# A change to a kernel

A Trainium2 kernel in Tile. Each change is traced through the code before it is run; then its result is given, and at the end why.

## The inputs

From the reference program:

~~~python
D_MODEL = 1024
BATCH = 1
SEQ = 512
DEPTH = 1
SSD_EXPAND = 2
D_SSD = SSD_EXPAND * D_MODEL
SSD_HEADDIM = 64
SSD_HEADS = D_SSD // SSD_HEADDIM
SSD_GROUPS = 8
SSD_STATE = 128
SSD_CONV = 4
SSD_CHUNK = 128
D_XBC = D_SSD + 2 * SSD_GROUPS * SSD_STATE
POOL_WINDOWS = (2, 4, 8, 16)
POOL_GROUPS = len(POOL_WINDOWS)
D_POOL = D_MODEL
POOL_GDIM = D_POOL // POOL_GROUPS
N_BRANCHES = 2
SPLIT_OFFSETS = (D_SSD, D_SSD + D_XBC, D_SSD + D_XBC + SSD_HEADS, D_SSD + D_XBC + SSD_HEADS + D_POOL)
D_IN_PROJ = D_SSD + D_XBC + SSD_HEADS + D_POOL + N_BRANCHES * D_MODEL
N_EXPERTS = 64
TOP_K = 8
N_EXPERT_GROUPS = 8
EXPERTS_PER_GROUP = N_EXPERTS // N_EXPERT_GROUPS
TOPK_GROUPS = 4
D_EXPERT = 256
D_SHARED = 256
ROUTED_SCALE = 2.5
MOE_BLOCK = 128
N_ADA = 6
EPS = 1e-6
kernel_name = 'hybrid_ssd_pool_moe_block'
~~~

## The kernel

This version passes the check below. Parts that the changes do not touch are left out, as marked.

~~~python
from contextlib import ExitStack
import numpy as np
import concourse.bass as bass
import concourse.bacc as bacc
import concourse.tile as tile
from concourse import mybir
from concourse.bass_utils import run_bass_kernel_spmd
from concourse.masks import make_identity
from concourse._compat import with_exitstack
F32 = mybir.dt.float32
F32R = mybir.dt.float32r
BF16 = mybir.dt.bfloat16
# ... lines 13 to 15 left out
AX = mybir.AxisListType
PSUM = bass.MemoryType.PSUM
DRAM = bass.MemoryType.DRAM
P = 128
T = 512
NT = 4
D = 1024
NK = 8
H = 32
G = 8
E = 64
EPS = 1e-6
OFF_Z, OFF_X, OFF_B, OFF_C, OFF_DT, OFF_XP, OFF_G = 0, 2048, 4096, 5120, 6144, 6176, 7200
WINDOWS = (2, 4, 8, 16)
class Ctx:
    pass
def split(k, raw, h, l):
    nc = k.nc
    nc.scalar.copy(h, raw)
    nc.vector.tensor_sub(l, raw, h.bitcast(F32))
def load_unit(k, pairs, n=2048):
    nc = k.nc
    raw = k.raw.tile([P, 2048], F32, name="raw", tag="raw")[:, :n]
    for view, src in pairs:
        nc.sync.dma_start(view(raw), src)
    h = k.hp.tile([P, 2048], F32R, name="wh", tag="wh")[:, :n]
    l = k.lp.tile([P, 2048], F32R, name="wl", tag="wl")[:, :n]
    split(k, raw, h, l)
    return h, l
def mm3(k, out, sh, sl, mh, ml, first, last):
    nc = k.nc
    nc.tensor.matmul(out, sh, mh, start=first, stop=False)
    nc.tensor.matmul(out, sh, ml, start=False, stop=False)
    nc.tensor.matmul(out, sl, mh, start=False, stop=last)
def rsqrt_mean(k, out, ss, n):
    nc = k.nc
    nc.gpsimd.tensor_scalar(out, ss, 1.0 / n, EPS, op0=ALU.mult, op1=ALU.add)
    nc.gpsimd.tensor_tensor(out, out, k.mhalf[:, :out.shape[1]], op=ALU.pow)
def constants(k):
    nc, cp, a = k.nc, k.const, k.a
    k.ident = cp.tile([P, P], F32, name="ident")
    make_identity(nc, k.ident)
# ... lines 58 to 62 left out
    nc.gpsimd.affine_select(k.triU, k.ones, pattern=[[1, P]], compare_op=ALU.is_ge, fill=0.0, base=0, channel_multiplier=-1)
    k.sufL = cp.tile([P, P], F32, name="sufL")
    nc.gpsimd.affine_select(k.sufL, k.ones, pattern=[[-1, P]], compare_op=ALU.is_gt, fill=0.0, base=0, channel_multiplier=1)
# ... lines 66 to 75 left out
    nc.gpsimd.iota(rec, pattern=[[1, 16]], base=1, channel_multiplier=0, allow_small_or_imprecise_dtypes=True)
    k.rec = cp.tile([P, 16], F32, name="recip")
    nc.vector.reciprocal(k.rec, rec)
    def rowb(src, n, name):
        t = cp.tile([P, n], F32, name=name)
        nc.gpsimd.dma_start(t, src.partition_broadcast(P))
        return t
    k.g1 = cp.tile([P, 8], F32, name="g1")
    with nc.allow_non_contiguous_dma(reason="small per-channel parameters"):
        nc.gpsimd.dma_start(k.g1, a.b_ada[0, 2048:3072].rearrange("(b p) -> p b", p=P))
    k.dtb = rowb(a.dt_bias[0], H, "dtb")
    k.negA = rowb(a.A_log[0], H, "negA")
    k.dsk = rowb(a.D_skip[0], H, "dsk")
def conv_params(k, pool, ps):
# ... lines 90 to 93 left out
    nc.tensor.transpose(t[:, :P], cwr, k.ident)
# ... lines 95 to 98 left out
    nc.tensor.transpose(t[:, :32], cbr, k.ident[:32, :32])
    nc.vector.tensor_copy(k.cb, t[:, :32])
def ada_acc(k, acc, u):
    nc = k.nc
    w = k.raw.tile([P, 2048], F32, name="raw", tag="raw")
    wv = w.rearrange("p (k f) -> p k f", k=NK)
    nc.sync.dma_start(wv, k.a.w_ada[0].rearrange("(p k) f -> p k f", k=NK)[:, :, u * 256:(u + 1) * 256])
    nc.vector.tensor_scalar(acc, wv[:, 0, :], k.cact[:, 0:1], None, op0=ALU.mult)
    for i in range(1, NK):
        nc.vector.scalar_tensor_tensor(acc, wv[:, i, :], k.cact[:, i:i + 1], acc, op0=ALU.mult, op1=ALU.add)
def ada_row(k, u):
# ... lines 110 to 112 left out
    if u < 12:
        ps = k.tr.tile([P, 512], F32, name="tr", tag="tr")
        for i in range(2):
            nc.tensor.matmul(ps[:, i:i + 1], acc[:, i * P:(i + 1) * P], k.ones[:, 0:1], start=True, stop=True)
        c = slice((u - 8) * 2, (u - 8) * 2 + 2)
        nc.vector.tensor_add(k.g1[:, c], ps[:, :2], k.g1[:, c])
# ... lines 119 to 121 left out
    ps = k.tr.tile([P, 512], F32, name="tr", tag="tr")
# ... lines 123 to 125 left out
    nc.gpsimd.dma_start(k.modrow[:, (u - 8) * 256:(u - 7) * 256], row)
def z_tile(k, t, h, l, zs, n):
    nc = k.nc
    ps = k.mm.tile([P, 512], F32, name="mm", tag="mm")
    ts_ = slice(t * P, (t + 1) * P)
    for kk in range(NK):
        mm3(k, ps[:, :n], k.uh[:, kk, ts_], k.ul[:, kk, ts_], h[:, kk, :], l[:, kk, :], kk == 0, kk == NK - 1)
# ... lines 133 to 135 left out
def prologue(k, pool):
# ... lines 137 to 146 left out
    for t in range(NT):
        x = pool.tile([P, D], F32, name="xin", bufs=4)
        nc.scalar.dma_start(x, a.x[0, t * P:(t + 1) * P, :])
        xs.append(x)
    constants(k)
    conv_params(k, pool, k.tr)
    ss = pool.tile([P, NT], F32, name="pss")
    inv = pool.tile([P, NT], F32, name="pinv")
    xT = pool.tile([P, NK, T], F32, name="xT")
    sq = pool.tile([P, D], F32, name="psq")
    for t in range(NT):
        nc.scalar.activation(sq, xs[t], AF.Square, accum_out=ss[:, t:t + 1])
        rsqrt_mean(k, inv[:, t:t + 1], ss[:, t:t + 1], D)
        nc.vector.tensor_scalar(xs[t], xs[t], inv[:, t:t + 1], None, op0=ALU.mult)
        xv = xs[t].rearrange("p (q k) -> p k q", k=NK)
        for hf in range(2):
            ps = k.tr.tile([P, 512], F32, name="tr", tag="tr")
            for q in range(4):
                nc.tensor.transpose(ps[:, q * P:(q + 1) * P], xv[:, hf * 4 + q, :], k.ident)
            nc.scalar.copy(xT[:, hf * 4:hf * 4 + 4, t * P:(t + 1) * P], ps.rearrange("p (q t) -> p q t", q=4))
# ... lines 167 to 171 left out
    for s in range(2):
        for kk in range(NK):
            nc.tensor.matmul(cols[:, s * NK + kk:s * NK + kk + 1], accv[:, s, kk, :], k.ones[:, 0:1], start=True, stop=True)
# ... lines 175 to 177 left out
    nc.vector.scalar_tensor_tensor(acol, mod[:, 8:16], 1.0, gcol, op0=ALU.add, op1=ALU.mult)
    for kk in range(NK):
        uf = pool.tile([P, T], F32, name="uf", bufs=2)
        nc.vector.tensor_scalar(uf, xT[:, kk, :], acol[:, kk:kk + 1], mod[:, kk:kk + 1], op0=ALU.mult, op1=ALU.add)
        split(k, uf, k.uh[:, kk, :], k.ul[:, kk, :])
# ... lines 183 to 188 left out
    split(k, z0, z0h, z0l)
    k.zs0 = k.zp.tile([P, NT, 256], F32, name="zs", tag="zs")
# ... lines 191 to 195 left out
    nc.vector.scalar_tensor_tensor(e, v, -1.0, v, op0=ALU.mult, op1=ALU.min)
    nc.scalar.activation(e, e, AF.Exp)
    w = pool.tile([P, n], F32, name="spw")
    nc.vector.tensor_scalar(w, e, 2.0, None, op0=ALU.add)
    nc.vector.reciprocal(w, w)
# ... lines 201 to 204 left out
    nc.vector.tensor_scalar(s, w2, 2.0 / 17, 2.0 / 15, op0=ALU.mult, op1=ALU.add)
    for d in (13, 11, 9, 7, 5, 3, 1):
        nc.vector.tensor_mul(s, s, w2)
        nc.vector.tensor_scalar(s, s, 2.0 / d, None, op0=ALU.add)
    nc.vector.tensor_mul(s, s, w)
    nc.vector.scalar_tensor_tensor(v, v, 0.0, s, op0=ALU.max, op1=ALU.add)
    nc.scalar.activation(k.negA, k.negA, AF.Exp)
    av = pool.tile([P, NT, H], F32, name="av")
    nc.vector.scalar_tensor_tensor(av, k.dt, -1.0, k.negA[:, None, :].to_broadcast([P, NT, H]), op0=ALU.mult, op1=ALU.mult)
# ... lines 214 to 217 left out
    ps = k.tr.tile([P, 512], F32, name="tr", tag="tr")
# ... lines 219 to 222 left out
def conv_block(k, ps, blk, out):
    nc = k.nc
    cv = k.wk.tile([P, T], F32, name="cv", bufs=2)
    nc.scalar.activation(cv, ps, AF.Identity, bias=k.cb[:, blk:blk + 1], scale=k.cw[:, 96 + blk:97 + blk])
    for sft in (1, 2, 3):
        j = 3 - sft
        nc.vector.scalar_tensor_tensor(cv[:, sft:], ps[:, :T - sft], k.cw[:, j * 32 + blk:j * 32 + blk + 1], cv[:, sft:],
                                       op0=ALU.mult, op1=ALU.add)
    nc.scalar.activation(out, cv, AF.Silu)
def project_T(k, wh, wl, sl):
    ps = k.mm.tile([P, 512], F32, name="mm", tag="mm")
    for kk in range(NK):
        mm3(k, ps, wh[:, kk, sl], wl[:, kk, sl], k.uh[:, kk, :], k.ul[:, kk, :], kk == 0, kk == NK - 1)
# ... lines 236 to 247 left out
def branch_out(k, wrows, yh, yl, acc, first):
    nc = k.nc
    vj = lambda t: t.rearrange("p (j d) -> p j d", j=2)
    wh, wl = load_unit(k, [(vj, wrows.rearrange("(p j) d -> p j d", j=2))])
    wh, wl = vj(wh), vj(wl)
    for db in range(8):
        ps = k.mm.tile([P, 512], F32, name="mm", tag="mm")
        for j in range(2):
            sl = slice(db * P, (db + 1) * P)
            mm3(k, ps, wh[:, j, sl], wl[:, j, sl], yh[:, j, :], yl[:, j, :], j == 0, j == 1)
        if first:
            nc.scalar.copy(acc[:, db, :], ps)
# ... lines 260 to 263 left out
def ssd_project(k, g, r):
    nc, wk = k.nc, k.wk
    xh, xl = w_in_unit(k, OFF_X + g * 256)
    bh, bl = w_in_unit2(k, OFF_B + g * 128, OFF_C + g * 128)
    r.xsT = wk.tile([P, 2, T], F32, name="xsT", bufs=2)
    for m in range(2):
        conv_block(k, project_T(k, xh, xl, slice(m * P, (m + 1) * P)), 2 * g + m, r.xsT[:, m, :])
# ... lines 271 to 273 left out
    conv_block(k, project_T(k, bh, bl, slice(0, P)), 16 + g, r.BT)
    yield
    conv_block(k, project_T(k, bh, bl, slice(P, 2 * P)), 24 + g, r.CT)
# ... lines 277 to 279 left out
    else:
        zh, zl = w_in_unit(k, OFF_Z + g * 256)
        r.zs = k.zp.tile([P, NT, 256], F32, name="zs", tag="zs")
# ... lines 283 to 286 left out
def ssd_scan(k, g, r):
    nc, wk = k.nc, k.wk
    h4 = slice(4 * g, 4 * g + 4)
# ... lines 290 to 293 left out
    for hf in range(2):
        ps = k.tr.tile([P, 512], F32, name="tr", tag="tr")
        for q in range(2):
            t = hf * 2 + q
            for m in range(2):
                nc.tensor.transpose(ps[:, q * 256 + m * P:q * 256 + (m + 1) * P], xsT[:, m, t * P:(t + 1) * P], k.ident)
        pv = ps.rearrange("p (t h d) -> p t h d", t=2, h=4)
        th = slice(hf * 2, hf * 2 + 2)
        nc.vector.tensor_mul(xdt[:, th], pv, k.dt[:, th, h4, None].to_broadcast([P, 2, 4, 64]))
        nc.scalar.copy(xsr[:, th], pv)
    nc.gpsimd.tensor_mul(xdec, xdt[:, 0:3], k.dec[:, 0:3, h4, None].to_broadcast([P, 3, 4, 64]))
    nc.gpsimd.tensor_mul(xsr, xsr, k.dsk[:, None, h4, None].to_broadcast([P, NT, 4, 64]))
    yield
    Bt = wk.tile([P, 3, P], F32, name="Bt")
    ps = k.tr.tile([P, 512], F32, name="tr", tag="tr")
    for c in range(3):
        nc.tensor.transpose(ps[:, c * P:(c + 1) * P], BT[:, c * P:(c + 1) * P], k.ident)
    nc.scalar.copy(Bt.rearrange("p c n -> p (c n)"), ps[:, :3 * P])
    cbm = wk.tile([P, NT, P], F32, name="cbm")
    ps = k.tr.tile([P, 512], F32, name="tr", tag="tr")
    for c in range(NT):
        nc.tensor.matmul(ps[:, c * P:(c + 1) * P], BT[:, c * P:(c + 1) * P], CT[:, c * P:(c + 1) * P], start=True, stop=True)
    nc.vector.tensor_mul(cbm, ps.rearrange("p (c l) -> p c l", c=NT), k.triU[:, None, :].to_broadcast([P, NT, P]))
    yield
    Lts = []
    tri = k.triU[:, None, :].to_broadcast([P, 4, P])
    def decay(c):
        mh = wk.tile([P, 4, P], F32R, name="movh", bufs=1)
        ml = wk.tile([P, 4, P], F32R, name="movl", bufs=1)
        nc.vector.tensor_mul(mh, tri, k.ah[:, c, h4, None].to_broadcast([P, 4, P]))
        nc.vector.tensor_mul(ml, tri, k.al[:, c, h4, None].to_broadcast([P, 4, P]))
        ps = k.sd.tile([P, 512], F32, name="sd", tag="sd")
# ... lines 326 to 329 left out
        nc.vector.tensor_mul(Lt, Lt, cbm[:, c, None, :].to_broadcast([P, 4, P]))
        Lts.append(Lt)
    prev = [None] * NT
    def state(c):
# ... lines 334 to 339 left out
        else:
            nc.vector.tensor_mul(pr, prev[c], k.cdec[:, c, h4, None].to_broadcast([P, 4, 64]))
# ... lines 342 to 344 left out
    ss = wk.tile([P, NT], F32, name="yss", bufs=2)
    inv = wk.tile([P, NT], F32, name="yinv", bufs=2)
    def out(c):
# ... lines 348 to 355 left out
        if c > 0:
            yo = wk.tile([P, 4, 64], F32, name="yo", bufs=2)
            nc.vector.tensor_mul(yo, ydv[:, 1], k.ecs[:, c, h4, None].to_broadcast([P, 4, 64]))
            nc.vector.tensor_add(y[:, c], y[:, c], yo)
        yc = y[:, c].rearrange("p h d -> p (h d)")
        nc.vector.tensor_mul(yc, yc, zs[:, c, :])
        sq = wk.tile([P, 256], F32, name="ysq", tag="xpad")
        nc.scalar.activation(sq, yc, AF.Square, accum_out=ss[:, c:c + 1])
# ... lines 364 to 380 left out
    rsqrt_mean(k, inv, ss, 256)
    for c in range(NT):
        yc = y[:, c].rearrange("p h d -> p (h d)")
        nc.vector.tensor_scalar(yc, yc, inv[:, c:c + 1], None, op0=ALU.mult)
# ... lines 385 to 388 left out
    for j in range(2):
        ps = k.tr.tile([P, 512], F32, name="tr", tag="tr")
        for c in range(NT):
            nc.tensor.transpose(ps[:, c * P:(c + 1) * P], yv[:, c, j, :], k.ident)
        gcol = k.ng[:, 2 * g + j:2 * g + j + 1]
        nc.scalar.activation(r.yh[:, j, :], ps, AF.Copy, scale=gcol)
        nc.vector.scalar_tensor_tensor(r.yl[:, j, :], ps, gcol, r.yh[:, j, :].bitcast(F32), op0=ALU.mult, op1=ALU.subtract)
def pool_group(k, gi):
    nc, a, wk = k.nc, k.a, k.wk
    w = WINDOWS[gi]
    xh, xl = w_in_unit(k, OFF_XP + gi * 256)
    ph = wk.tile([P, 2, T], F32R, name="plh")
    pl = wk.tile([P, 2, T], F32R, name="pll")
    for m in range(2):
        ps = project_T(k, xh, xl, slice(m * P, (m + 1) * P))
        xp = wk.tile([P, 16 + T], F32, name="xpad")
        nc.gpsimd.memset(xp[:, :16], 0.0)
        nc.scalar.copy(xp[:, 16:], ps)
        s = wk.tile([P, 16 + T], F32, name="pls", tag="cv", bufs=2)
        s2 = wk.tile([P, 16 + T], F32, name="pls2", tag="cv", bufs=2)
        cur, step, lo = xp, 1, 0
        for dst in (s, s2, s, s2)[:gi + 1]:
            lo += step
            nc.vector.tensor_add(dst[:, lo:], cur[:, lo:], cur[:, lo - step:16 + T - step])
            cur, step = dst, step * 2
        nc.vector.tensor_mul(cur[:, 16:16 + w - 1], cur[:, 16:16 + w - 1], k.rec[:, :w - 1])
        nc.vector.tensor_scalar(cur[:, 15 + w:], cur[:, 15 + w:], 1.0 / w, None, op0=ALU.mult)
        nc.vector.tensor_sub(cur[:, 16:], cur[:, 16:], xp[:, 16:])
        split(k, cur[:, 16:], ph[:, m, :], pl[:, m, :])
        yield
    vm = lambda t: t.rearrange("p (m d) -> p m d", m=2)
    wh, wl = load_unit(k, [(vm, a.pool_w[0, gi].rearrange("(m p) d -> p m d", p=P))], 512)
    whv = wh.rearrange("p (m q j) -> p m j q", m=2, j=2)
    wlv = wl.rearrange("p (m q j) -> p m j q", m=2, j=2)
    yh = wk.tile([P, 2, T], F32R, name="pTh")
    yl = wk.tile([P, 2, T], F32R, name="pTl")
    yield
    for j in range(2):
        ps = k.mm.tile([P, 512], F32, name="mm", tag="mm")
        for m in range(2):
            mm3(k, ps, whv[:, m, j, :], wlv[:, m, j, :], ph[:, m, :], pl[:, m, :], m == 0, m == 1)
        scol = k.psc[:, 2 * gi + j:2 * gi + j + 1]
        nc.scalar.activation(yh[:, j, :], ps, AF.Copy, scale=scol)
        nc.vector.scalar_tensor_tensor(yl[:, j, :], ps, scol, yh[:, j, :].bitcast(F32), op0=ALU.mult, op1=ALU.subtract)
    yield
    yield from branch_out(k, a.w_br_pool[0, gi * 256:(gi + 1) * 256, :], yh, yl, k.yp, gi == 0)
def weave(dense, thin, ratio):
    dense, n = iter(dense), 0
    for _ in dense:
        n += 1
        if n >= ratio:
            n -= ratio
            next(thin, None)
    for _ in thin:
        pass
def mixer(k):
    a = k.a
    rs = [Ctx() for _ in range(G)]
    def dense(g):
        if g + 1 < G:
            yield from ssd_project(k, g + 1, rs[g + 1])
        if g > 0:
            yield from branch_out(k, a.w_br_ssd[0, (g - 1) * 256:g * 256, :], rs[g - 1].yh, rs[g - 1].yl, k.ys, g == 1)
        ada_row(k, 8 + 2 * g)
        ada_row(k, 9 + 2 * g)
        if g % 2 == 1:
            yield from pool_group(k, g // 2)
    for _ in ssd_project(k, 0, rs[0]):
        pass
    for g in range(G):
        weave(dense(g), ssd_scan(k, g, rs[g]), 1)
    for _ in branch_out(k, a.w_br_ssd[0, 7 * 256:, :], rs[7].yh, rs[7].yl, k.ys, False):
        pass
def merge(k, mg):
    nc = k.nc
    mh = mg.tile([P, NK, T], F32R, name="mh")
    ml = mg.tile([P, NK, T], F32R, name="ml")
    for i in range(4):
        sh, sl = w_in_unit(k, OFF_G + i * 256)
        qh, ql = w_in_unit(k, OFF_G + D + i * 256)
        for m in range(2):
            db = 2 * i + m
            gs = mg.tile([P, T], F32, name="gs", bufs=2)
            gp = mg.tile([P, T], F32, name="gp", bufs=2)
            nc.scalar.activation(gs, project_T(k, sh, sl, slice(m * P, (m + 1) * P)), AF.Sigmoid)
            nc.scalar.activation(gp, project_T(k, qh, ql, slice(m * P, (m + 1) * P)), AF.Sigmoid)
            nc.vector.tensor_mul(gs, gs, k.ys[:, db, :])
            nc.vector.tensor_mul(gp, gp, k.yp[:, db, :])
            nc.vector.tensor_add(gs, gs, gp)
            split(k, gs, mh[:, db, :], ml[:, db, :])
    return mh, ml
def mix_out(k, mg, mh, ml):
    nc, a = k.nc, k.a
    nc.gpsimd.dma_start(k.hs, a.x[0].rearrange("(t p) d -> p t d", p=P))
    wv = a.w_out[0].rearrange("(j p) f -> p j f", p=P)
    v3 = lambda t: t.rearrange("p (j f) -> p j f", j=NK)
    for i in range(4):
        wh, wl = load_unit(k, [(v3, wv[:, :, i * 256:(i + 1) * 256])])
        wh, wl = v3(wh), v3(wl)
        for m in range(2):
            db = 2 * i + m
            ps = k.mm.tile([P, 512], F32, name="mm", tag="mm")
            sl = slice(m * P, (m + 1) * P)
            for j in range(NK):
                mm3(k, ps, wh[:, j, sl], wl[:, j, sl], mh[:, j, :], ml[:, j, :], j == 0, j == NK - 1)
            mx = mg.tile([P, T], F32, name="mx", tag="gs", bufs=2)
            nc.scalar.activation(mx, ps, AF.Copy, scale=k.g1[:, db:db + 1])
            pt = k.tr.tile([P, 512], F32, name="tr", tag="tr")
            for t in range(NT):
                nc.tensor.transpose(pt[:, t * P:(t + 1) * P], mx[:, t * P:(t + 1) * P], k.ident)
            hv = k.hs[:, :, db * P:(db + 1) * P]
            nc.vector.tensor_add(hv, hv, pt.rearrange("p (t d) -> p t d", t=NT))
def rowb(k, pool, src, name):
# ... lines 502 to 546 stand in the diff
        nc.vector.max(top[:, i, :], chg[:, i, :])
    gs = rp.tile([P, NT, 8], F32, name="gsc")
    nc.vector.tensor_add(gs.rearrange("p t g -> p (t g)"), top[:, :, 0], top[:, :, 1])
    low = rp.tile([P, 8, 8], F32, name="low")
    nc.gpsimd.memset(low, 1.0)
    nc.gpsimd.affine_select(low, low, pattern=[[1, 8], [-1, 8]], compare_op=ALU.is_gt, fill=0.0, base=0, channel_multiplier=0)
    gt = rp.tile([P, NT, 8, 8], F32, name="gt")
    eq = rp.tile([P, NT, 8, 8], F32, name="eq")
    other = gs[:, :, None, :].to_broadcast([P, NT, 8, 8])
    mine = gs[:, :, :, None].to_broadcast([P, NT, 8, 8])
    nc.vector.tensor_tensor(gt, other, mine, op=ALU.is_gt)
    nc.vector.tensor_tensor(eq, other, mine, op=ALU.is_equal)
    nc.vector.tensor_mul(eq, eq, low[:, None, :, :].to_broadcast([P, NT, 8, 8]))
    nc.vector.tensor_add(gt, gt, eq)
    rank = rp.tile([P, NT * 8], F32, name="rank")
    nc.vector.tensor_reduce(rank, gt.rearrange("p t g j -> p (t g) j"), axis=AX.X, op=ALU.add)
    gm = rp.tile([P, NT * 8], F32, name="gm")
    nc.vector.tensor_scalar(gm, rank, 4.0, None, op0=ALU.is_lt)
    pen = rp.tile([P, NT * 8], F32, name="pen")
    nc.vector.tensor_scalar(pen, gm, -1.0, 3.0e38, op0=ALU.add, op1=ALU.mult)
    nc.vector.tensor_mul(chg, chg, gm[:, :, None].to_broadcast([P, NT * 8, 8]))
    nc.vector.tensor_add(chg, chg, pen[:, :, None].to_broadcast([P, NT * 8, 8]))
    rep = rp.tile([P, NT, E], F32, name="rep")
    best = rp.tile([P, NT, 8], F32, name="best")
    for t in range(NT):
        nc.vector.max(best[:, t, :], ch[:, t, :])
        nc.vector.match_replace(rep[:, t, :], best[:, t, :], ch[:, t, :], -3.3e38)
    sel = rp.tile([P, NT, E], F32, name="sel")
    nc.vector.tensor_tensor(sel, rep, ch, op=ALU.is_lt)
    selb = rp.tile([P, NT, E], BF16, name="selb")
    nc.vector.tensor_copy(selb, sel)
    pos = k.ix.tile([P, NT + 1, E], F32, name="pos", tag="ix")
    onesb = rp.tile([P, P], BF16, name="onesb")
    nc.vector.memset(onesb, 1.0)
    befb = rp.tile([P, P], BF16, name="befb")
    nc.vector.tensor_sub(befb, k.triU, k.ident)
    for t in range(NT):
        for q in range(t):
            nc.tensor.matmul(pos[:, t, :], onesb, selb[:, q, :], start=q == 0, stop=False)
        nc.tensor.matmul(pos[:, t, :], befb, selb[:, t, :], start=t == 0, stop=True)
    for q in range(NT):
        nc.tensor.matmul(pos[:, NT, :], onesb, selb[:, q, :], start=q == 0, stop=q == NT - 1)
    k.posm = mp.tile([P, NT, E], F32, name="posm")
    nc.vector.scalar_tensor_tensor(k.posm, pos[:, 0:NT, :], 1.0, sel, op0=ALU.add, op1=ALU.mult)
    nc.vector.tensor_scalar(k.posm, k.posm, -1.0, None, op0=ALU.add)
    cnt = rp.tile([P, E], F32, name="cnt")
    nc.vector.tensor_copy(cnt, pos[:, NT, :])
    k.over = mp.tile([P, E], I32, name="over")
    nc.vector.tensor_scalar(k.over, cnt, float(P), None, op0=ALU.is_gt)
    cm = rp.tile([P, 1], F32, name="cm")
# ... lines 597 to 609 stand in the diff
    while step < E:
# ... lines 611 to 632 stand in the diff
        k.nc.vector.tensor_scalar(oh[:, t], k.iota[:, :nb, :], pm[:, t:t + 1], None, op0=ALU.is_equal)
    return oh
def slot_rows(k, oh, vv, nb):
    nc, wp = k.nc, k.wp
    ps = k.ix.tile([P, nb, 4], F32, name="ixp", tag="ix")
    for b in range(nb):
        for t in range(NT):
            nc.tensor.matmul(ps[:, b, 0:3], oh[:, t, b, :], vv[:, t, :], start=t == 0, stop=t == NT - 1)
    fx = wp.tile([P, 4, nb], F32, name="fx", bufs=2)
    nc.vector.tensor_copy(fx[:, 0:3, :], ps[:, :, 0:3].rearrange("p b c -> p c b"))
    idx = wp.tile([P, 2, nb], I32, name="idx", bufs=6)
    nc.vector.scalar_tensor_tensor(fx[:, 3, :], fx[:, 0, :], 4096.0, fx[:, 1, :], op0=ALU.add, op1=ALU.add)
    nc.vector.tensor_copy(idx[:, 0, :], fx[:, 3, :])
    nc.vector.scalar_tensor_tensor(idx[:, 1, :], fx[:, 3, :], 8.0, fx[:, 2, :], op0=ALU.mult, op1=ALU.add)
    return idx
def gather(k, idx, b, xg):
# ... lines 649 to 726 stand in the diff
    nc = k.nc
    y = k.wp.tile([P, D], F32, name="yout", bufs=2)
    for n in range(2):
# ... lines 730 to 759 stand in the diff
            dn[e] = load_down(k, a.we_down[0, e])
    def onehot(e):
        if e < E:
            oh[e] = slot_onehot(k, k.posm[:, :, e], 2)
    def index(e):
        if e < E:
            idx[e] = slot_rows(k, oh.pop(e), k.V[:, :, e, :], 2)
    def fetch(e):
# ... lines 768 to 808 stand in the diff
    with tc.If(r):
        with nc.allow_non_contiguous_dma(reason="positions by expert, in the rare case"):
            for t in range(NT):
                nc.gpsimd.dma_start(k.pmd[:, :, t].rearrange("e p -> p e"), k.posm[:, t, :])
                nc.gpsimd.dma_start(k.pmd[:, :, NT + t].rearrange("e p -> p e"), k.kk[:, t, :])
        with tc.For_i(0, E, 1) as e:
            es = bass.ds(e, 1)
# ... lines 816 to 822 stand in the diff
            nc.vector.tensor_copy(vv[:, :, 0:2], k.V[:, :, 0, 0:2])
            nc.vector.tensor_copy(vv[:, :, 2], pk[:, NT:])
            for b in (2, 3):
# ... lines 826 to 832 stand in the diff
    gf = rowb(k, fp, a.final_norm_g, "gfin")
    ss = fp.tile([P, NT], F32, name="oss")
    inv = fp.tile([P, NT], F32, name="oinv")
    for t in range(NT):
        yv = k.Y[t * 1024:(t + 1) * 1024, :].rearrange("(p q) d -> p q d", q=8)
        acc = fp.tile([P, D], F32, name="oacc", bufs=2)
        for hf in range(4):
            yt = fp.tile([P, 2, D], F32, name="yin", bufs=5)
            nc.sync.dma_start(yt, yv[:, hf * 2:hf * 2 + 2, :])
            for q in range(2):
                w = k.w8[:, t, hf * 2 + q:hf * 2 + q + 1]
                if hf == 0 and q == 0:
                    nc.vector.tensor_scalar(acc, yt[:, q, :], w, None, op0=ALU.mult)
                else:
                    nc.vector.scalar_tensor_tensor(acc, yt[:, q, :], w, acc, op0=ALU.mult, op1=ALU.add)
        nc.vector.tensor_mul(acc, acc, g2)
        nc.vector.tensor_add(acc, acc, k.hs[:, t, :])
        o = fp.tile([P, D], F32, name="oo", bufs=2)
        nc.scalar.activation(o, acc, AF.Square, accum_out=ss[:, t:t + 1])
        rsqrt_mean(k, inv[:, t:t + 1], ss[:, t:t + 1], D)
        nc.vector.scalar_tensor_tensor(o, acc, inv[:, t:t + 1], gf, op0=ALU.mult, op1=ALU.mult)
        nc.scalar.dma_start(out[0, t * P:(t + 1) * P, :], o)
@with_exitstack
def block_kernel(ctx, tc, a, out):
    nc = tc.nc
    k = Ctx()
    k.nc, k.tc, k.a = nc, tc, a
    ent = ctx.enter_context
    dram = ent(tc.tile_pool(name="dram", bufs=1, space=DRAM))
    k.modrow = dram.tile([1, 4096], F32, name="modrow")
    k.u2d = dram.tile([T, D], F32, name="u2d")
    k.Y = dram.tile([8 * T, D], F32, name="Y")
    k.pmd = dram.tile([E, P, 2 * NT], F32, name="pmd")
    k.const = ent(tc.tile_pool(name="const", bufs=1))
    k.raw = ent(tc.tile_pool(name="raw", bufs=2))
    k.hp = ent(tc.tile_pool(name="hp", bufs=2))
    k.lp = ent(tc.tile_pool(name="lp", bufs=2))
    with ExitStack() as p1:
        k.mm = p1.enter_context(tc.tile_pool(name="mm", bufs=3, space=PSUM))
        k.tr = p1.enter_context(tc.tile_pool(name="tr", bufs=2, space=PSUM))
        k.sd = p1.enter_context(tc.tile_pool(name="sd", bufs=3, space=PSUM))
        for n in ("dt", "ah", "al", "ecs", "dec", "cdec"):
            setattr(k, n, k.const.tile([P, NT, H], F32, name="c_" + n))
# ... lines 876 to 894 stand in the diff
    k.gu = ent(tc.tile_pool(name="gu", bufs=2, space=PSUM))
# ... lines 896 to 927 stand in the diff
def kernel(**inputs):
    nc = bacc.Bacc("TRN2", target_bir_lowering=False, num_devices=1)
    a, arrays = Ctx(), {}
    for name, value in inputs.items():
        value = np.asarray(value)
        t = nc.dram_tensor(f"in_{name}_dram", value.shape, mybir.dt.from_np(value.dtype), kind="ExternalInput")
        setattr(a, name, t.ap())
        arrays[f"in_{name}_dram"] = value
    out = nc.dram_tensor("out_0_dram", inputs["x"].shape, F32, kind="ExternalOutput").ap()
    with tile.TileContext(nc) as tc:
        block_kernel(tc, a, out)
    nc.finalize()
    return run_bass_kernel_spmd(nc, [arrays], core_ids=[0]).results[0]["out_0_dram"]
~~~

## The check

Each version is built for the chip and then run in the instruction-level simulator with its race detector on. The run must end, and the outputs must be finite and agree with the reference within bounds. A version can fail by a data race, a semaphore race, a deadlock, NaN or inf, wrong values, a read of memory that it has not written, or a refusal by the build. The simulator fills memory that was never written with NaN and refuses most reads of bytes that still belong to an earlier tile. Tile gives a tile its slot at its first write; tiles of one tag take their slots in the order in which the code first writes them, while other ready work may be reordered; a deadlock over slots is found when the kernel is built.

## Change 1, to the kernel above

~~~diff
--- before.py
+++ after.py
@@ -502,45 +502,43 @@
     t = pool.tile([P, D], F32, name=name)
     k.nc.gpsimd.dma_start(t, src.partition_broadcast(P))
     return t
+def ffn_rows(k, fp, tmp):
+    nc, a = k.nc, k.a
+    k.sh2 = rowb(k, fp, k.modrow[0, D:2 * D], "sh2")
+    k.a2 = rowb(k, fp, k.modrow[0, 2 * D:3 * D], "a2")
+    gf = rowb(k, tmp, a.norm_ffn_g[0], "gf")
+    nc.vector.scalar_tensor_tensor(k.a2, k.a2, 1.0, gf, op0=ALU.add, op1=ALU.mult)
+    k.g2 = rowb(k, fp, k.modrow[0, 3 * D:4 * D], "g2s")
+    k.wr = fp.tile([P, NK, E], F32, name="wr")
+    nc.gpsimd.dma_start(k.wr, a.w_router[0].rearrange("(p k) e -> p k e", k=NK))
+    k.rb = fp.tile([P, E], F32, name="rb")
+    nc.gpsimd.dma_start(k.rb, a.router_bias[0].partition_broadcast(P))
 def ffn_norm(k, sp):
-    nc, a = k.nc, k.a
-    sh2 = rowb(k, sp, k.modrow[0, D:2 * D], "sh2")
-    a2 = rowb(k, sp, k.modrow[0, 2 * D:3 * D], "a2")
-    gf = rowb(k, sp, a.norm_ffn_g[0], "gf")
-    nc.vector.scalar_tensor_tensor(a2, a2, 1.0, gf, op0=ALU.add, op1=ALU.mult)
-    wr = sp.tile([P, NK, E], F32, name="wr")
-    nc.gpsimd.dma_start(wr, a.w_router[0].rearrange("(p k) e -> p k e", k=NK))
+    nc = k.nc
     ss = sp.tile([P, NT], F32, name="fss")
     inv = sp.tile([P, NT], F32, name="finv")
     lg = k.ix.tile([P, NT, E], F32, name="lg", tag="ix")
     for t in range(NT):
-        ht = k.hs[:, t, :]
+        sq = sp.tile([P, D], F32, name="fsq", tag="uf2")
+        nc.scalar.activation(sq, k.hs[:, t, :], AF.Square, accum_out=ss[:, t:t + 1])
+    rsqrt_mean(k, inv, ss, D)
+    for t in range(NT):
         u2 = sp.tile([P, D], F32, name="u2", bufs=2)
-        nc.scalar.activation(u2, ht, AF.Square, accum_out=ss[:, t:t + 1])
-        rsqrt_mean(k, inv[:, t:t + 1], ss[:, t:t + 1], D)
-        nc.vector.scalar_tensor_tensor(u2, ht, inv[:, t:t + 1], a2, op0=ALU.mult, op1=ALU.mult)
-        nc.vector.tensor_add(u2, u2, sh2)
+        nc.vector.scalar_tensor_tensor(u2, k.hs[:, t, :], inv[:, t:t + 1], k.a2, op0=ALU.mult, op1=ALU.mult)
+        nc.vector.tensor_add(u2, u2, k.sh2)
         nc.sync.dma_start(k.u2d[t * P:(t + 1) * P, :], u2)
-        uv = u2.rearrange("p (q k) -> p k q", k=NK)
-        uf = sp.tile([P, NK, P], F32, name="uf2", bufs=2)
-        for hf in range(2):
-            ps = k.xt.tile([P, 512], F32, name="xt", tag="xt")
-            for q in range(4):
-                nc.tensor.transpose(ps[:, q * P:(q + 1) * P], uv[:, hf * 4 + q, :], k.ident)
-            ks = slice(hf * 4, hf * 4 + 4)
-            nc.scalar.copy(uf[:, ks, :], ps.rearrange("p (q t) -> p q t", q=4))
-            split(k, uf[:, ks, :], k.u2h[:, ks, t * P:(t + 1) * P], k.u2l[:, ks, t * P:(t + 1) * P])
+        uf = sp.tile([P, NK, P], F32, name="uf2")
+        ts_ = slice(t * P, (t + 1) * P)
+        turn(k, u2, (k.u2h[:, :, ts_], k.u2l[:, :, ts_]), uf)
         for kk in range(NK):
-            nc.tensor.matmul(lg[:, t, :], uf[:, kk, :], wr[:, kk, :], start=kk == 0, stop=kk == NK - 1)
+            nc.tensor.matmul(lg[:, t, :], uf[:, kk, :], k.wr[:, kk, :], start=kk == 0, stop=kk == NK - 1)
     return lg
 def route(k, rp, lg):
     nc, a, mp = k.nc, k.a, k.keep
-    rb = rp.tile([P, E], F32, name="rb")
-    nc.gpsimd.dma_start(rb, a.router_bias[0].partition_broadcast(P))
     sc = rp.tile([P, NT, E], F32, name="sc")
     nc.scalar.activation(sc, lg, AF.Sigmoid)
     ch = rp.tile([P, NT, E], F32, name="ch")
-    nc.vector.tensor_add(ch, sc, rb[:, None, :].to_broadcast([P, NT, E]))
+    nc.vector.tensor_add(ch, sc, k.rb[:, None, :].to_broadcast([P, NT, E]))
     top = rp.tile([P, NT * 8, 8], F32, name="top")
     chg = ch.rearrange("p t (g j) -> p (t g) j", j=8)
     for i in range(NT * 8):
@@ -597,13 +595,6 @@
     nc.vector.tensor_reduce(cm, cnt, axis=AX.X, op=ALU.max)
     k.rare = mp.tile([P, 1], I32, name="rare")
     nc.vector.tensor_scalar(k.rare, cm, 2.0 * P, None, op0=ALU.is_gt)
-    w = rp.tile([P, NT, E], F32, name="wts")
-    nc.vector.tensor_mul(w, sc, sel)
-    ws = rp.tile([P, NT], F32, name="wsum")
-    nc.vector.tensor_reduce(ws, w, axis=AX.X, op=ALU.add)
-    nc.vector.reciprocal(ws, ws)
-    nc.vector.tensor_mul(w, w, ws[:, :, None].to_broadcast([P, NT, E]))
-    nc.vector.tensor_scalar(w, w, 2.5, None, op0=ALU.mult)
     ka = rp.tile([P, NT, E], F32, name="ka")
     kb = rp.tile([P, NT, E], F32, name="kb")
     cur, nxt, step = sel, ka, 1
@@ -611,22 +602,29 @@
         nc.vector.tensor_copy(nxt[:, :, :step], cur[:, :, :step])
         nc.vector.tensor_add(nxt[:, :, step:], cur[:, :, step:], cur[:, :, :E - step])
         cur, nxt, step = nxt, (kb if nxt is ka else ka), step * 2
-    kk = nxt
-    nc.vector.tensor_sub(kk, cur, sel)
-    k.w8 = mp.tile([P, NT, 8], F32, name="w8")
-    for q in range(8):
-        tmp = rp.tile([P, NT, E], F32, name="w8t", bufs=2)
-        nc.vector.scalar_tensor_tensor(tmp, kk, float(q), w, op0=ALU.is_equal, op1=ALU.mult)
-        nc.vector.tensor_reduce(k.w8[:, :, q], tmp, axis=AX.X, op=ALU.add)
+    k.kk = mp.tile([P, NT, E], F32, name="kkeep")
+    nc.vector.tensor_sub(k.kk, cur, sel)
     pc = rp.tile([P, 1], F32, name="pc")
     nc.gpsimd.iota(pc, pattern=[[0, 1]], base=0, channel_multiplier=1, allow_small_or_imprecise_dtypes=True)
     k.V = mp.tile([P, NT, E, 3], BF16, name="V")
     nc.vector.tensor_copy(k.V[:, :, :, 0], pc[:, :, None].to_broadcast([P, NT, E]))
     for t in range(NT):
         nc.gpsimd.memset(k.V[:, t, :, 1], float(128 * t - 4096))
-    nc.vector.tensor_copy(k.V[:, :, :, 2], kk)
-    k.kk = mp.tile([P, NT, E], F32, name="kkeep")
-    nc.gpsimd.tensor_copy(k.kk, kk)
+    nc.vector.tensor_copy(k.V[:, :, :, 2], k.kk)
+    k.w8 = mp.tile([P, NT, 8], F32, name="w8")
+    def weights():
+        w = k.wn = mp.tile([P, NT, E], F32, name="wts")
+        nc.vector.tensor_mul(w, sc, sel)
+        ws = rp.tile([P, NT], F32, name="wsum")
+        nc.vector.tensor_reduce(ws, w, axis=AX.X, op=ALU.add)
+        nc.vector.reciprocal(ws, ws)
+        nc.vector.tensor_mul(w, w, ws[:, :, None].to_broadcast([P, NT, E]))
+        nc.vector.tensor_scalar(w, w, 2.5, None, op0=ALU.mult)
+    return weights
+def weight_of(k, q):
+    tmp = k.wp.tile([P, NT, E], F32, name="w8t")
+    k.nc.vector.scalar_tensor_tensor(tmp, k.kk, float(q), k.wn, op0=ALU.is_equal, op1=ALU.mult)
+    k.nc.vector.tensor_reduce(k.w8[:, :, q], tmp, axis=AX.X, op=ALU.add)
 def slot_onehot(k, pm, nb):
     oh = k.wp.tile([P, NT, nb, P], BF16, name="oh", bufs=2)
     for t in range(NT):
@@ -649,78 +647,80 @@
     k.nc.gpsimd.indirect_dma_start(out=xg, out_offset=None, in_=k.u2d, bounds_check=T - 1, oob_is_err=False,
                                    in_offset=bass.IndirectOffsetOnAxis(ap=idx[:, 0, b:b + 1], axis=0))
     return xg
-def turn(k, xg):
-    nc = k.nc
-    xv = xg.rearrange("p (q k) -> p k q", k=NK)
-    xh = k.wp.tile([P, NK, P], F32R, name="xh", bufs=2)
-    xl = k.wp.tile([P, NK, P], F32R, name="xl", bufs=2)
+def turn(k, src, x, full=None):
+    nc = k.nc
+    xv = src.rearrange("p (q k) -> p k q", k=NK)
     for hf in range(2):
         ps = k.xt.tile([P, 512], F32, name="xt", tag="xt")
         for q in range(4):
             nc.tensor.transpose(ps[:, q * P:(q + 1) * P], xv[:, hf * 4 + q, :], k.ident)
         ks = slice(hf * 4, hf * 4 + 4)
         pv = ps.rearrange("p (q t) -> p q t", q=4)
-        nc.scalar.copy(xh[:, ks, :], pv)
-        nc.vector.tensor_sub(xl[:, ks, :], pv, xh[:, ks, :].bitcast(F32))
-    return xh, xl
-def unit_alloc(k):
-    raws, hs, ls = k.rings
-    n = k.nu
-    k.nu += 1
-    return (raws[n % len(raws)].tile([P, 2048], F32, name="raw", tag="raw"),
-            hs[n % len(hs)].tile([P, 2048], F32R, name="wh", tag="wh"),
-            ls[n % len(ls)].tile([P, 2048], F32R, name="wl", tag="wl"))
+        if full is not None:
+            nc.scalar.copy(full[:, ks, :], pv)
+        nc.scalar.copy(x[0][:, ks, :], pv)
+        nc.vector.tensor_sub(x[1][:, ks, :], pv, x[0][:, ks, :].bitcast(F32))
+    return x
+class Unit:
+    def __init__(self, k):
+        ring = k.rings[0]
+        self.raw = ring[k.nu % len(ring)].tile([P, 2048], F32, name="raw", tag="raw")
+        k.nu += 1
+    def split(self, k):
+        hs, ls = k.rings[1:]
+        self.h = hs[k.ns % len(hs)].tile([P, 2048], F32R, name="wh", tag="wh")
+        self.l = ls[k.ns % len(ls)].tile([P, 2048], F32R, name="wl", tag="wl")
+        k.ns += 1
+        split(k, self.raw, self.h, self.l)
 def load_gu(k, gate, up):
     gv, uv = (w.rearrange("(p k) f -> p k f", k=NK) for w in (gate, up))
     units = []
     for hf in range(2):
-        raw, h, l = unit_alloc(k)
-        rv = raw.rearrange("p (k s f) -> p k s f", k=4, s=2)
+        unit = Unit(k)
+        rv = unit.raw.rearrange("p (k s f) -> p k s f", k=4, s=2)
         k.nc.sync.dma_start(rv[:, :, 0, :], gv[:, hf * 4:hf * 4 + 4, :])
         k.nc.sync.dma_start(rv[:, :, 1, :], uv[:, hf * 4:hf * 4 + 4, :])
-        units.append((raw, h, l))
+        units.append(unit)
     return units
 def load_down(k, down):
-    raw, h, l = unit_alloc(k)
-    k.nc.sync.dma_start(raw.rearrange("p (j d) -> p j d", j=2), down.rearrange("(p j) d -> p j d", j=2))
-    return raw, h, l
-def gate_up_mm(k, x, units):
+    unit = Unit(k)
+    k.nc.sync.dma_start(unit.raw.rearrange("p (j d) -> p j d", j=2), down.rearrange("(p j) d -> p j d", j=2))
+    return unit
+def gate_up_mm(k, x, units, ps=None, halves=(0, 1)):
     xh, xl = x
-    ps = k.gu.tile([P, 512], F32, name="gu", tag="gu")
-    for kk in range(NK):
-        _, h, l = units[kk // 4]
-        sl = slice((kk % 4) * 512, (kk % 4) * 512 + 512)
-        mm3(k, ps, xh[:, kk, :], xl[:, kk, :], h[:, sl], l[:, sl], kk == 0, kk == NK - 1)
+    if ps is None:
+        ps = k.gu.tile([P, 512], F32, name="gu", tag="gu")
+    for hf in halves:
+        h, l = units[hf].h, units[hf].l
+        for q in range(4):
+            kk = hf * 4 + q
+            sl = slice(q * 512, q * 512 + 512)
+            mm3(k, ps, xh[:, kk, :], xl[:, kk, :], h[:, sl], l[:, sl], kk == 0, kk == NK - 1)
     return ps
 def gate_act(k, ps):
     nc = k.nc
-    hid = k.wp.tile([P, 256], F32, name="hid", bufs=2)
+    hid = k.wp.tile([P, 256], F32, name="hid", bufs=3)
     nc.scalar.activation(hid, ps[:, :256], AF.Silu)
     nc.vector.tensor_mul(hid, hid, ps[:, 256:])
     return hid
-def gate_up(k, x, units):
-    return gate_act(k, gate_up_mm(k, x, units))
-def down_in(k, hid):
+def down_in(k, hid, hx):
     nc = k.nc
     hv = hid.rearrange("p (q j) -> p j q", j=2)
-    ps = k.ht.tile([P, 256], F32, name="ht", tag="ht")
+    ps = k.ht.tile([P, 2, P], F32, name="ht", tag="ht")
     for j in range(2):
-        nc.tensor.transpose(ps[:, j * P:(j + 1) * P], hv[:, j, :], k.ident)
-    hh = k.wp.tile([P, 256], F32R, name="hh", bufs=2)
-    hl = k.wp.tile([P, 256], F32R, name="hl", bufs=2)
-    nc.scalar.copy(hh, ps)
-    nc.vector.tensor_sub(hl, ps, hh.bitcast(F32))
-    return hh, hl
+        nc.tensor.transpose(ps[:, j, :], hv[:, j, :], k.ident)
+    nc.scalar.copy(hx[0], ps)
+    nc.vector.tensor_sub(hx[1], ps, hx[0].bitcast(F32))
+    return hx
 def down(k, hx, unit):
     hh, hl = hx
-    _, wh, wl = unit
+    wh, wl = unit.h, unit.l
     out = []
     for n in range(2):
         ps = k.yo.tile([P, 512], F32, name="yo", tag="yo")
         for j in range(2):
             sl = slice(j * D + n * 512, j * D + n * 512 + 512)
-            js = slice(j * P, (j + 1) * P)
-            mm3(k, ps, hh[:, js], hl[:, js], wh[:, sl], wl[:, sl], j == 0, j == 1)
+            mm3(k, ps, hh[:, j, :], hl[:, j, :], wh[:, sl], wl[:, sl], j == 0, j == 1)
         out.append(ps)
     return out
 def scatter(k, idx, b, ps):
@@ -730,30 +730,35 @@
         nc.scalar.copy(y[:, n * 512:(n + 1) * 512], ps[n])
     nc.gpsimd.indirect_dma_start(out=k.Y, out_offset=bass.IndirectOffsetOnAxis(ap=idx[:, 1, b:b + 1], axis=0), in_=y, in_offset=None,
                                  bounds_check=8 * T - 1, oob_is_err=False)
-def whole_block(k, xg, idx, b, gu, dn):
-    hid = gate_up(k, turn(k, xg), gu)
-    scatter(k, idx, b, down(k, down_in(k, hid), dn))
-def shared_expert(k, sp):
-    nc, a = k.nc, k.a
-    gu = load_gu(k, a.ws_gate[0], a.ws_up[0])
-    dn = load_down(k, a.ws_down[0])
-    for u in gu + [dn]:
-        split(k, *u)
-    g2 = rowb(k, sp, k.modrow[0, 3 * D:4 * D], "g2s")
-    for t in range(NT):
-        ts_ = slice(t * P, (t + 1) * P)
-        hid = gate_up(k, (k.u2h[:, :, ts_], k.u2l[:, :, ts_]), gu)
-        ps = down(k, down_in(k, hid), dn)
+def whole_block(k, xg, idx, b, gu, dn, xT, hx):
+    hid = gate_act(k, gate_up_mm(k, turn(k, xg, xT), gu))
+    scatter(k, idx, b, down(k, down_in(k, hid, hx), dn))
+def shared_expert(k, sp, gu, dn):
+    nc = k.nc
+    x = [tuple(u[:, :, t * P:(t + 1) * P] for u in (k.u2h, k.u2l)) for t in range(NT)]
+    ps = [(k.gu if t < 2 else k.yo).tile([P, 512], F32, name="gus", tag="gu" if t < 2 else "yo") for t in range(NT)]
+    for t in range(NT):
+        gate_up_mm(k, x[t], gu, ps[t], (0,))
+    dn.split(k)
+    hx = [tuple(u[:, 0:2, t * P:(t + 1) * P] for u in (k.u2h, k.u2l)) for t in range(NT)]
+    for t in range(NT):
+        gate_up_mm(k, x[t], gu, ps[t], (1,))
+        if t > 0:
+            down_in(k, hid, hx[t - 1])
+        hid = gate_act(k, ps[t])
+    down_in(k, hid, hx[NT - 1])
+    for t in range(NT):
+        po = down(k, hx[t], dn)
         for n in range(2):
             tmp = sp.tile([P, 512], F32, name="shy", bufs=2)
             ns = slice(n * 512, (n + 1) * 512)
-            nc.vector.tensor_mul(tmp, ps[n], g2[:, ns])
-            nc.vector.tensor_add(k.hs[:, t, ns], k.hs[:, t, ns], tmp)
-def experts(k):
+            nc.vector.tensor_mul(tmp, po[n], k.g2[:, ns])
+            nc.gpsimd.tensor_add(k.hs[:, t, ns], k.hs[:, t, ns], tmp)
+def experts(k, weights, shared):
     nc, tc, a = k.nc, k.tc, k.a
     ET = mybir.EngineType
     mine = (ET.PE, ET.Activation, ET.DVE, ET.Pool)
-    idx, xg, xT, gu, dn, oh = {}, {}, {}, {}, {}, {}
+    idx, xg, gu, dn, oh = {}, {}, {}, {}, {}
     def load(e):
         if e < E:
             gu[e] = load_gu(k, a.we_gate[0, e], a.we_up[0, e])
@@ -768,41 +773,48 @@
         if e < E:
             xg[e] = gather(k, idx[e], 0, k.xg[e % 3])
     load(0)
-    load(1)
     for e in range(3):
         onehot(e)
         index(e)
-    onehot(3)
     fetch(0)
     fetch(1)
+    weights()
+    shared()
+    onehot(3)
     for u in gu[0]:
-        split(k, *u)
-    xT[0] = turn(k, xg[0])
+        u.split(k)
+    load(1)
+    turn(k, xg[0], k.xT[0])
     with tc.manual_schedule():
-        hx = None
+        def last_down(e):
+            if e > 0:
+                scatter(k, idx[e - 1], 0, down(k, k.hx[(e - 1) % 2], dn[e - 1]))
         for e in range(E):
+            xT, xnext = k.xT[e % 2], k.xT[(e + 1) % 2]
+            hx, hlast = k.hx[e % 2], k.hx[(e + 1) % 2]
             fetch(e + 2)
             r = nc.values_load(k.over[0:1, e:e + 1], min_val=0, max_val=1, engines=mine)
             with tc.If(r):
                 gather(k, idx[e], 1, k.xg[3])
-            hid_ps = gate_up_mm(k, xT[e], gu[e])
-            split(k, *dn[e])
+            gps = gate_up_mm(k, xT, gu[e])
+            dn[e].split(k)
             if e + 1 < E:
-                split(k, *gu[e + 1][0])
-            hid = gate_act(k, hid_ps)
+                gu[e + 1][0].split(k)
+            hid = gate_act(k, gps)
             if e + 1 < E:
-                xT[e + 1] = turn(k, xg[e + 1])
-            index(e + 3)
-            if e > 0:
-                scatter(k, idx[e - 1], 0, down(k, hx, dn[e - 1]))
-            hx = down_in(k, hid)
+                turn(k, xg[e + 1], xnext)
+            last_down(e)
+            down_in(k, hid, hx)
             if e + 1 < E:
-                split(k, *gu[e + 1][1])
-            onehot(e + 4)
+                gu[e + 1][1].split(k)
             load(e + 2)
             with tc.If(r):
-                whole_block(k, k.xg[3], idx[e], 1, gu[e], dn[e])
-        scatter(k, idx[E - 1], 0, down(k, hx, dn[E - 1]))
+                whole_block(k, k.xg[3], idx[e], 1, gu[e], dn[e], xT, hlast)
+            index(e + 3)
+            onehot(e + 4)
+            if 8 <= e < 16:
+                weight_of(k, e - 8)
+        last_down(E)
 def rare_blocks(k):
     nc, tc, a = k.nc, k.tc, k.a
     r = nc.values_load(k.rare[0:1, 0:1], min_val=0, max_val=1)
@@ -816,7 +828,7 @@
             gu = load_gu(k, a.we_gate[0, es].rearrange("o d f -> (o d) f"), a.we_up[0, es].rearrange("o d f -> (o d) f"))
             dn = load_down(k, a.we_down[0, es].rearrange("o d f -> (o d) f"))
             for u in gu + [dn]:
-                split(k, *u)
+                u.split(k)
             pk = k.wp.tile([P, 2 * NT], F32, name="pk")
             nc.sync.dma_start(pk, k.pmd[es].rearrange("o p t -> (o p) t"))
             vv = k.wp.tile([P, NT, 3], BF16, name="vv")
@@ -826,7 +838,7 @@
                 pm = k.wp.tile([P, NT], F32, name="pmb", bufs=2)
                 nc.vector.tensor_scalar(pm, pk[:, :NT], -128.0 * b, None, op0=ALU.add)
                 idx = slot_rows(k, slot_onehot(k, pm, 1), vv, 1)
-                whole_block(k, gather(k, idx, 0, k.xg[3]), idx, 0, gu, dn)
+                whole_block(k, gather(k, idx, 0, k.xg[3]), idx, 0, gu, dn, k.xT[0], k.hx[0])
 def finish(k, fp, out):
     nc, a = k.nc, k.a
     g2 = rowb(k, fp, k.modrow[0, 3 * D:4 * D], "g2f")
@@ -876,19 +888,23 @@
         up = p1.enter_context(tc.tile_pool(name="up", bufs=1))
         k.uh = up.tile([P, NK, T], F32R, name="uh")
         k.ul = up.tile([P, NK, T], F32R, name="ul")
-        k.zp = p1.enter_context(tc.tile_pool(name="zp", bufs=2))
+        k.wkstack = ExitStack()
+        k.zp = k.wkstack.enter_context(tc.tile_pool(name="zp", bufs=2, side="right"))
         with tc.tile_pool(name="pro", bufs=1) as pro:
             prologue(k, pro)
         accp = p1.enter_context(tc.tile_pool(name="accp", bufs=1))
         k.ys = accp.tile([P, NK, T], F32, name="ys")
         k.yp = accp.tile([P, NK, T], F32, name="yp")
-        k.wkstack = ExitStack()
         k.wk = k.wkstack.enter_context(tc.tile_pool(name="wk", bufs=1))
         mixer(k)
         k.wkstack.close()
         hsp = ent(tc.tile_pool(name="hsp", bufs=1, side="right"))
         k.hs = hsp.tile([P, NT, D], F32, name="hs")
+        k.keep = ent(tc.tile_pool(name="keep", bufs=1, side="right"))
+        fr = ExitStack()
+        frp = fr.enter_context(tc.tile_pool(name="frp", bufs=1, side="right"))
         with tc.tile_pool(name="mg", bufs=1) as mg:
+            ffn_rows(k, frp, mg)
             mh, ml = merge(k, mg)
             mix_out(k, mg, mh, ml)
     k.xt = ent(tc.tile_pool(name="xt", bufs=2, space=PSUM))
@@ -896,32 +912,42 @@
     k.ht = ent(tc.tile_pool(name="ht", bufs=1, space=PSUM))
     k.yo = ent(tc.tile_pool(name="yo", bufs=2, space=PSUM))
     k.ix = ent(tc.tile_pool(name="ix", bufs=1, space=PSUM))
-    k.rings = ([k.raw], [k.hp], [k.lp])
-    k.nu = 0
-    k.wp = ent(tc.tile_pool(name="wp", bufs=1))
-    k.keep = keep = ent(tc.tile_pool(name="keep", bufs=1, side="right"))
-    iot = keep.tile([P, 2, P], F32, name="iotaf")
-    nc.gpsimd.iota(iot, pattern=[[P, 2], [1, P]], base=0, channel_multiplier=0, allow_small_or_imprecise_dtypes=True)
-    k.iota = keep.tile([P, 2, P], BF16, name="iota")
-    nc.vector.tensor_copy(k.iota, iot)
-    k.xg = [keep.tile([P, D], F32, name=f"xg{i}") for i in range(4)]
-    for t in k.xg:
-        nc.gpsimd.memset(t, 0.0)
-    with tc.tile_pool(name="sp", bufs=1) as sp:
+    with ExitStack() as p2:
+        raw2 = p2.enter_context(tc.tile_pool(name="raw2", bufs=2))
+        k.wp = p2.enter_context(tc.tile_pool(name="wp", bufs=1))
+        k.rings = ([k.raw, k.raw, raw2, raw2], [k.hp], [k.lp])
+        k.nu = k.ns = 0
+        iot = k.wp.tile([P, 2, P], F32, name="iotaf")
+        nc.gpsimd.iota(iot, pattern=[[P, 2], [1, P]], base=0, channel_multiplier=0, allow_small_or_imprecise_dtypes=True)
+        k.iota = k.keep.tile([P, 2, P], BF16, name="iota")
+        nc.vector.tensor_copy(k.iota, iot)
+        k.xg = [k.wp.tile([P, D], F32, name=f"xg{i}") for i in range(4)]
+        for t in k.xg:
+            nc.gpsimd.memset(t, 0.0)
+        k.xT = [tuple(k.wp.tile([P, NK, P], F32R, name=f"x{n}{i}") for n in "hl") for i in range(2)]
+        k.hx = [tuple(k.wp.tile([P, 2, P], F32R, name=f"h{n}{i}") for n in "hl") for i in range(2)]
+        spx = ExitStack()
+        sp = spx.enter_context(tc.tile_pool(name="sp", bufs=1))
         k.u2h = sp.tile([P, NK, T], F32R, name="u2h")
         k.u2l = sp.tile([P, NK, T], F32R, name="u2l")
+        sgu = load_gu(k, a.ws_gate[0], a.ws_up[0])
+        sdn = load_down(k, a.ws_down[0])
+        for u in sgu:
+            u.split(k)
         with tc.tile_pool(name="fnp", bufs=1) as fnp:
             lg = ffn_norm(k, fnp)
-        with tc.tile_pool(name="rp", bufs=1) as rp:
-            route(k, rp, lg)
-            shared_expert(k, rp)
-    with ExitStack() as p2:
-        raw2 = p2.enter_context(tc.tile_pool(name="raw2", bufs=2))
-        hp2 = p2.enter_context(tc.tile_pool(name="hp2", bufs=3))
-        lp2 = p2.enter_context(tc.tile_pool(name="lp2", bufs=3))
-        k.rings = ([k.raw, k.raw, raw2, raw2], [k.hp] * 2 + [hp2] * 3, [k.lp] * 2 + [lp2] * 3)
-        k.nu = 0
-        experts(k)
+        rp = spx.enter_context(tc.tile_pool(name="rp", bufs=1))
+        weights = route(k, rp, lg)
+        def shared():
+            shared_expert(k, rp, sgu, sdn)
+            spx.close()
+            fr.close()
+            hp2 = p2.enter_context(tc.tile_pool(name="hp2", bufs=3))
+            lp2 = p2.enter_context(tc.tile_pool(name="lp2", bufs=3))
+            k.ns = 0
+            k.rings[1][:] = [hp2] * 3 + [k.hp] * 2
+            k.rings[2][:] = [lp2] * 3 + [k.lp] * 2
+        experts(k, weights, shared)
         rare_blocks(k)
     with tc.tile_pool(name="fp", bufs=1) as fp:
         finish(k, fp, out)
~~~

### Trace

1. The diff, in order.
 - `ffn_rows` (new): `sh2`, `a2`, `g2`, `wr`, `rb` in `frp`, `gf` in `mg`; read by `ffn_norm`, `route` and `shared_expert`.
 - `ffn_norm`: all squares first (tag `uf2`, one slot), one `rsqrt_mean`, then `turn` into `u2h`/`u2l`.
 - `route`: weights become a closure; `kk` and `wts` go to `keep`; `weight_of` fills `w8`.
 - `turn`, `down_in`: destinations are passed in.
 - `Unit`: `raw` is taken at load, `wh`/`wl` at split, with counters `nu` and `ns`.
 - `shared_expert`: four accumulators over tags `gu` and `yo`; `hx` overlays `u2h`/`u2l`.
 - `experts`: fixed `xT`/`hx` pairs, new order.
 - `block_kernel`: `zp` moves right, `keep` and `frp` open early, `xg` moves to `wp`, `hp2`/`lp2` open inside `shared()`.

2. Who writes the rows of `ffn_rows`? It reads `modrow` columns 1024 to 4095. `ada_row` writes `(u - 8) * 256` for u from 12 to 23, all in `mixer`, which is traced earlier, and `modrow` is a tracked DRAM tile. `a2` and `gf` feed a VectorE op with SBUF inputs. `fr.close()` comes after `shared_expert`, the last reader of `g2`. The names are all defined before they are read.

3. `ffn_norm`. Could `fsq` and `uf2` in one slot block each other? Four `fsq` writes precede all four `uf` writes in code, and each `fsq` has no later reader. Each `uf` is released by its eight `lg` matmuls before the next. `inv` is [P,4] with `k.mhalf[:, :4]`, the width the scan already uses. `turn` writes `x[0]` by ScalarE from PSUM, and the subtraction has one PSUM input, within the Trainium skill's PSUM rule that a VectorE instruction takes at most one tensor from PSUM.

4. Raw ring, `[k.raw, k.raw, raw2, raw2]`. `sgu` is nu 0 and 1, `sdn` 2. `load(0)` takes 3, 4, 5: nu 3 is the free second `raw2` slot; 4 and 5 reuse the slots of `sgu`, already split. `load(1)` takes 6 (`sdn`, split in `shared`), 7 (nu 3, `gu[0][0]`, split just above) and 8 (nu 4, split).
 At e=0 `load(2)` takes 9, 10, 11 over nu 5 (`dn[0]`), 6 and 7 (`gu[1]`), all split earlier in that trip. At e=1, 12 to 14 cover 8, 9, 10: `dn[1]`, `gu[2][0]`, `gu[2][1]`, again split. The pattern repeats every trip through `load(63)` at e=61. No load waits on a later split.

5. `wh`/`wl` before the loop. `k.hp` has two slots, both held by `sgu`. Does `dn.split(k)` ask for a third too early? It follows the four calls with halves `(0,)`, the last readers of `sgu[0].h`; the slot is free once those matmuls end, and none of them needs `dn`. It closes.

6. `wh`/`wl` in the loop, `[hp2]*3 + [k.hp]*2`. ns 0, 1 are `gu[0]`, 2 `dn[0]`, 3 and 4 `gu[1]`. At e=1 `dn[1]` (5) reuses ns 0 and `gu[2][0]` (6) ns 1, last read by `whole_block` at e=0. `gu[2][1]` (7) reuses ns 2, `dn[0]`, last read by `last_down(1)`, which stands above that split. At e=2, 8 and 9 reuse `gu[1]`; 10 reuses `dn[1]` after `last_down(2)`. At e=63 only `dn[63]` is split. Every reuse follows its last reader in the manual order.

7. `shared_expert` overlay. Is `u2h[:, 0:2, ts]` overwritten while it is still a matmul operand? Chunks kk 0 to 3 are read in the `(0,)` pass, and `down_in(k, hid, hx[t - 1])` stands after the `(1,)` pass for t-1, so only finished columns are overwritten, with the write-after-read tracked. At t=0 the `if` skips an undefined `hid`; the last `down_in` handles t=3.
 The open groups lie in four different banks, and kk==0 alone starts, kk==7 alone stops. The PSUM page warns of two groups open in one bank; that is not the case here. `down` asks for `yo` slots only after `gate_act(ps[3])`, so the two held by `ps[2]` and `ps[3]` are free.
 `nc.gpsimd.tensor_add` reads `hs` and `tmp`, both SBUF, which the skill's ban on GpSimd touching PSUM leaves alone; `po[n]` is read by VectorE.

8. Fixed pairs in the loop. At e=0 `turn` fills `xT[1]`, `down_in` fills `hx[0]`; the rare branch writes `xT[0]` after its `gate_up_mm`, and `hlast`=`hx[1]`, already consumed or not yet used. At e=1 `last_down` reads `hx[0]`, untouched by that branch, and `turn` refills `xT[0]`. After e=63 `last_down(64)` reads `hx[1]` and `dn[63]`. It matches.

9. Indices. At e, `fetch(e + 2)` needs `idx[e+2]`, made at e-1, and at e=0 by the first three. `index(e + 3)` pops `oh[e+3]`, made at e-1 or by `onehot(3)`. At most five `idx` are live against six buffers. `xg[(e+2)%3]` was turned at e-2.
 `weight_of` for e 8 to 15 gives q 0 to 7, so all of `w8` is written before `finish`. `weights()` writes `wn` and reads `sc` and `sel` before `rp` closes.

10. Pool order. Right side: `zp` closes with `wkstack` before `hsp`; then `hsp`, `keep`, `frp`, and `fr.close()` pops the top. Left: `raw2`, `wp`, `sp`, `rp`; `spx.close()` pops `rp`, `sp`, then `hp2`/`lp2` open. Both are last in, first out. `keep` receives tiles while `frp` is above it, as `wp` did under `sp` in the passing version; the sizes still have to be added.

11. Space at the tightest point, with `sp` and `rp` open, bytes per partition. `raw`, `hp`, `lp` 49152; `raw2` 16384. `wp`: `iotaf` 1024, `xg` 16384, `xT` 16384, `hx` 4096, `w8t` 1024, `oh` 4096, `hid` 3072, `yout` 8192, small tiles about 300, so about 54570. `sp` 32768. Right: `hs` 16384, `frp` 14592, `keep` about 5600. Subtotal about 189450.
 `rp`: nine 1024-byte tiles, about 2200 of smaller ones, `shy` 4096, so about 15550; `fnp` is smaller at about 12320. That makes 205000 without `const`. The printed `const` tiles come to roughly 6400, some of them in left-out lines. About 211400 stands against the skill's approximate 208 KiB, 212992. It fits narrowly; the left-out `const` lines keep this from being exact. With `mg` open the sum is about 203000, and the expert phase is smaller than the peak.

12. Weighing. The risky accesses, `dn.split` into `sgu[0]`'s slot and the overlay of `hx` on `u2h`, are closed by the `(0,)` loop and by the position of `down_in`. No race, unwritten read or slot cycle appears. The remaining exposure is a build refusal for space, with a margin near 1.5 KiB by this sum. The forecast is a pass.

Verdict before the run: it passes the check (chance of passing: 76 in 100).

### Result

The version passed the check.

## Why change 1 passed

A near version deadlocked:

~~~text
DeadlockException: Deadlock detected!
Tile wh_7009 (needed by I-7011, InstTensorCopy from kernel.py::34) is waiting for a slot of tag 'wh' (without tag= or offset=, a tile's tag is its name) of pool 'hp2' (bufs=3); all of that tag's slots are held by wh_6804, wh_6998, wh_7002.
Tile raw_7019 (needed by I-7020, InstDMACopy from kernel.py::687) is waiting for a slot of tag 'raw' (without tag= or offset=, a tile's tag is its name) of pool 'raw2' (bufs=2); all of that tag's slots are held by raw_6822, raw_6825.
If the tiles on a line above must be live at the same time, raise bufs= for their tag or give some of them another tag.
  line 971, in kernel: with tile.TileContext(nc) as tc:
~~~

From that version to this one (the hunks that bear on the fault; 2 others are left out):

~~~diff
--- before.py
+++ after.py
@@ -803,20 +803,12 @@
             hid = gate_act(k, gps)
             if e + 1 < E:
+                turn(k, xg[e + 1], xnext)
+            last_down(e)
+            down_in(k, hid, hx)
+            if e + 1 < E:
                 gu[e + 1][1].split(k)
             load(e + 2)
-            with tc.If(r) as branch:
-                turn(k, k.xg[3], xT)
-                last_down(e)
-                down_in(k, hid, hx)
-                g1 = gate_up_mm(k, xT, gu[e])
-                if e + 1 < E:
-                    turn(k, xg[e + 1], xnext)
-                down_in(k, gate_act(k, g1), hlast)
-                scatter(k, idx[e], 1, down(k, hlast, dn[e]))
-            with branch.Else():
-                if e + 1 < E:
-                    turn(k, xg[e + 1], xnext)
-                last_down(e)
-                down_in(k, hid, hx)
+            with tc.If(r):
+                whole_block(k, k.xg[3], idx[e], 1, gu[e], dn[e], xT, hlast)
             index(e + 3)
             onehot(e + 4)
~~~

The order at risk is in the `experts` loop, under `tc.manual_schedule()`: `last_down(e)` stands above `gu[e + 1][1].split(k)`. `k.rings[1]` is `[hp2] * 3 + [k.hp] * 2`. Splits 0, 1, 2 (`gu[0]`, `dn[0]`) fill `hp2`, and 3 and 4 (`gu[1]`) go to `k.hp`. At e=1, `dn[1]` (5) and `gu[2][0]` (6) take the two `hp2` slots of `gu[0]`. `gu[2][1]` (7) then needs the slot of `dn[0]`, whose last reader is `last_down(1)`. Here that reader comes first.

In the near version, `last_down(e)` sat inside `with tc.If(r) as branch:` and its `Else`, below the split. The message fits e=1: `wh_7009` is likely `gu[2][1]`, and the holders `wh_6804`, `wh_6998`, `wh_7002` are likely `dn[0]`, `dn[1]`, `gu[2][0]`.

The second line follows from the first. `load(3)` takes raw units 12 to 14, and unit 14 (`dn[3]`, likely `raw_7019`) needs unit 10, the raw of the unsplit `gu[2][1]`. The likely holders `raw_6822` and `raw_6825` are units 10 and 11.

The message shows only that all three slots are held; that a slot frees only after its tile's last access, here a read, is Tile's release rule, and the written order comes from the code. That build gave no program. The simulator pass does not settle the chip.

The trace in hindsight. The forecast was right. Step 6 decided it: "last read by `last_down(1)`, which stands above that split" is the order that the near version broke. Step 4's raw-ring count agrees with the second message line.

Step 11, false: "The printed `const` tiles come to roughly 6400". The printed allocations give 4576 bytes: six of 512 (3072), `ident` and `sufL` 1024, three `rowb` rows 384, `rec` 64, `g1` 32. The remainder rested on left-out lines, so the margin was a guess. The pass settles the doubt about space in the build. Step 12 named two other accesses as the risky ones and left out the order that the near run shows, which step 6 had closed.

To carry over. When weight tiles rotate through a ring of slots under a manual schedule, number the splits, find the tile whose slot each split takes, and check that this tile's last reader is written above the split.
